# A change to a kernel

A Trainium2 kernel in Tile. Each change is traced through the code before it is run; then its result is given, and at the end why.

## The inputs

From the reference program:

~~~python
D_MODEL = 1024
BATCH = 1
SEQ = 1024
DEPTH = 1
N_BRANCH = 3
MIX_W = D_MODEL // 2
RWKV_HEAD = 64
RWKV_HEADS = MIX_W // RWKV_HEAD
RWKV_DECAY_RANK = 64
RWKV_A_RANK = 64
RWKV_G_RANK = 128
RWKV_GN_EPS = RWKV_HEAD * 1e-5
S5_GROUP = 16
S5_GROUPS = MIX_W // S5_GROUP
S5_STATE = 64
GLA_HEADS = 4
GLA_DV = MIX_W // GLA_HEADS
GLA_DK = GLA_DV // 2
GLA_GATE_RANK = 16
GLA_GATE_NORM = 16.0
GLA_CHUNK = 64
N_MEM = 256
XA_HEADS = 4
XA_HEAD = D_MODEL // XA_HEADS
D_FF = 2816
CONV_W = 3
NORM_EPS = 1e-6
RWKV_SIZES = (MIX_W, MIX_W, MIX_W, RWKV_DECAY_RANK, RWKV_A_RANK, RWKV_G_RANK)
RWKV_COLS = 3 * MIX_W + RWKV_DECAY_RANK + RWKV_A_RANK + RWKV_G_RANK
S5_COLS = MIX_W
GLA_SIZES = (GLA_HEADS * GLA_DK, GLA_HEADS * GLA_DK, MIX_W, GLA_GATE_RANK, MIX_W)
GLA_COLS = 2 * GLA_HEADS * GLA_DK + 2 * MIX_W + GLA_GATE_RANK
GATE_COLS = N_BRANCH * D_MODEL
IN_SIZES = (RWKV_COLS, S5_COLS, GLA_COLS, GATE_COLS)
N_IN = RWKV_COLS + S5_COLS + GLA_COLS + GATE_COLS
~~~

The reference program's inputs, by name, type and shape:

~~~text
x: float32 [1, 1024, 1024]
mem: float32 [1, 256, 1024]
norm_mix: float32 [1, 1024]
w_in: float32 [1, 1024, 6928]
rw_mu: float32 [1, 1792]
rw_w0: float32 [1, 512]
rw_w_up: float32 [1, 64, 512]
rw_a0: float32 [1, 512]
rw_a_up: float32 [1, 64, 512]
rw_g_up: float32 [1, 128, 512]
rw_k_k: float32 [1, 512]
rw_k_a: float32 [1, 512]
rw_r_k: float32 [1, 8, 64]
rw_ln_w: float32 [1, 512]
rw_ln_b: float32 [1, 512]
s5_a_re: float32 [1, 32, 64]
s5_a_im: float32 [1, 32, 64]
s5_b_re: float32 [1, 32, 64, 16]
s5_b_im: float32 [1, 32, 64, 16]
s5_c_re: float32 [1, 32, 16, 64]
s5_c_im: float32 [1, 32, 16, 64]
s5_d: float32 [1, 32, 16]
s5_log_step: float32 [1, 32]
s5_w_glu: float32 [1, 512, 512]
s5_b_glu: float32 [1, 512]
gla_gk_up: float32 [1, 16, 256]
gla_gk_b: float32 [1, 256]
gla_norm: float32 [1, 128]
w_branch: float32 [1, 3, 512, 1024]
w_out: float32 [1, 1024, 1024]
norm_mem: float32 [1024]
norm_xattn: float32 [1, 1024]
xa_wq: float32 [1, 1024, 1024]
xa_wkv: float32 [1, 1024, 2048]
xa_wo: float32 [1, 1024, 1024]
norm_ffn: float32 [1, 1024]
ffn_w_up: float32 [1, 1024, 5632]
ffn_conv: float32 [1, 3, 5632]
ffn_conv_b: float32 [1, 5632]
ffn_w_down: float32 [1, 2816, 1024]
norm_final: float32 [1024]
~~~

## The kernel

This version passes the check below. Parts that the changes do not touch are left out, as marked.

~~~python
import math
from contextlib import ExitStack
import concourse.bass as bass
import concourse.tile as tile
from concourse import mybir
from concourse._compat import with_exitstack
from concourse.masks import make_identity
F32 = mybir.dt.float32
F32R = mybir.dt.float32r
I32 = mybir.dt.int32
AF = mybir.ActivationFunctionType
ALU = mybir.AluOpType
# ... lines 13 to 15 left out
T, D, MW = 1024, 1024, 512
C_RW, C_S5, C_GLA, C_GATE = 0, 1792, 2304, 3856
NFF = 22
# ... lines 19 to 30 left out
class Trunk:
    def __init__(self, ctx, tc, A, out):
        self.ctx, self.tc, self.nc, self.A, self.out = ctx, tc, tc.nc, A, out
        self.wraw = 4
        self.consts = {}
    def pool(self, ctx, name, bufs=1, space=None, side=None):
        if space is None:
            return ctx.enter_context(self.tc.tile_pool(name=name, bufs=bufs, side=side))
        return ctx.enter_context(self.tc.tile_pool(name=name, bufs=bufs, space=space))
    def setup(self):
        nc, ctx, A = self.nc, self.ctx, self.A
# ... lines 42 to 44 left out
        self.psm = self.pool(ctx, "psm", 4, PSUM)
        self.dr = self.pool(ctx, "dram", 1, DRAM)
        self.ident = cp.tile([128, 128], F32, name="ident")
# ... lines 48 to 71 left out
        nc, cp, A = self.nc, self.cp, self.A
# ... lines 73 to 103 left out
        nc, A = self.nc, self.A
# ... lines 105 to 120 left out
    def split(self, hi, lo, src):
        self.nc.scalar.copy(hi, src)
        self.nc.vector.tensor_tensor(lo, src, hi.bitcast(F32), op=ALU.subtract)
    def wunit(self, ap, k, cols):
        raw = self.wp.tile([128, 544], F32, tag="wraw", name="wraw", bufs=self.wraw)
        hi = self.wp.tile([128, 544], F32R, tag="whi", name="whi", bufs=4)
        lo = self.wp.tile([128, 544], F32R, tag="wlo", name="wlo", bufs=4)
# ... lines 128 to 134 left out
        nc.tensor.matmul(ps, lh, rh, start=first, stop=False)
        nc.tensor.matmul(ps, lh, rl, start=False, stop=False)
        nc.tensor.matmul(ps, ll, rh, start=False, stop=last)
    def fm_units(self, wap, KB):
        return [self.wunit(wap[u * 512:(u + 1) * 512, :], 4, 128) for u in range(KB // 4)]
    def fm_block(self, wap, rhs, KB, halves=2, N=512, by_half=False, us=None):
        us = us or self.fm_units(wap, KB)
        ps = self.psd.tile([128, 1024], F32, tag="d", name="ps_fm")
        hk = [(h, u) for h in range(halves) for u in range(KB // 4)]
        for h, u in hk if by_half else sorted(hk, key=lambda x: x[1]):
            w = us[u]
            for k in range(u * 4, u * 4 + 4):
                self.mm3(ps[:, h * 512:h * 512 + N], w[0][:, k % 4, :], w[1][:, k % 4, :],
                         rhs(k, h, 0), rhs(k, h, 1), k == 0, k == KB - 1)
        return ps
    def fm_pair(self, wap, j, rhs, KB):
        ps = self.psd.tile([128, 1024], F32, tag="d", name="ps_fm")
# ... lines 152 to 158 left out
    def tm_block(self, wap, lhs, KB, tts, evac, alt=False):
        n = wap.shape[1]
        ku = 512 // n if n <= 256 else 2 if n <= 272 else 1
        us = [self.wunit(wap[u * ku * 128:(u + 1) * ku * 128, :], ku, n) for u in range(KB // ku)]
        for i in range(0, len(tts), 4):
            part = tts[i:i + 4]
            if alt and i:
                o = [self.psm.tile([128, 512], F32, tag="m", name="ps_tm")[:, :n] for _ in part]
            else:
                ps = [self.psd.tile([128, 1024], F32, tag="d", name="ps_tm") for _ in range(-(-len(part) // 2))]
                o = [ps[j // 2][:, (j % 2) * 512:(j % 2) * 512 + n] for j in range(len(part))]
            for u, w in enumerate(us):
                for j, tt in enumerate(part):
                    for k in range(u * ku, u * ku + ku):
                        self.mm3(o[j], lhs(k, tt, 0), lhs(k, tt, 1), w[0][:, k % ku, :], w[1][:, k % ku, :], k == 0, k == KB - 1)
            for j, tt in enumerate(part):
                evac(tt, o[j])
    def new_T(self, pool, name):
        return {(k, l): pool.tile([128, T], F32R, tag=f"b{k}_{l}", name=f"{name}{k}_{l}") for k in range(8) for l in range(2)}
    def rsqrt_small(self, p, x, scale, eps, n, cols, rows=128):
# ... lines 179 to 184 left out
        for _ in range(3):
# ... lines 186 to 195 left out
    def norm_tile(self, p, xt, rs):
        h = p.tile([128, D], F32, tag="hn", name="hn", bufs=5)
        self.nc.vector.tensor_scalar(h[:], xt, rs, None, op0=ALU.mult)
        return h
    def sumsq(self, p, xt, ss):
        sq = p.tile([128, D], F32, tag="sq", name="sq", bufs=1)
        self.nc.scalar.activation(sq[:], xt, AF.Square, accum_out=ss)
    def to_fm(self, hs, gain, dst, whole=None):
        nc = self.nc
        n = len(hs) * 128
        for k in range(8):
            ps = self.psm.tile([128, 512], F32, tag="m", name="ps_t")
            for i, h in enumerate(hs):
                nc.tensor.transpose(ps[:, i * 128:i * 128 + 128], h[:, k * 128:k * 128 + 128], self.ident[:])
# ... lines 210 to 216 stand in the diff
        with ExitStack() as c2:
            p = self.pool(c2, "nrm")
            def load(src):
                t = p.tile([128, D], F32, tag="xt", name="xt", bufs=8)
                self.nc.sync.dma_start(t[:], src)
                return t
            def scales(xs):
                n = len(xs)
                ss = p.tile([128, 4], F32, tag="ss", name="ss", bufs=2)
                for i, xt in enumerate(xs):
                    self.sumsq(p, xt[:], ss[:, i:i + 1])
                return self.rsqrt_small(p, ss[:, :n], 1 / D, EPS, 3, n)
            def norm(xs, gain, dst):
                rs = scales(xs)
                self.to_fm([self.norm_tile(p, xt[:], rs[:, i:i + 1]) for i, xt in enumerate(xs)], gain, dst)
# ... lines 232 to 240 left out
            for i in range(2):
                self.nc.vector.tensor_scalar(dg[:, i * 128:i * 128 + 128], self.ident[:], self.mrs[:, i:i + 1], None, op0=ALU.mult)
            ps = self.psm.tile([128, 512], F32, tag="m", name="ps_rb")
            self.nc.tensor.matmul(ps[:, :256], ones[:], dg[:], start=True, stop=True)
            self.nc.scalar.copy(self.mrb[:], ps[:, :256])
            xs = []
            def load_x():
                for _ in range(4):
                    xs.append(load(self.A["x"][0, len(xs) * 128:len(xs) * 128 + 128, :]))
            def norm_half(h):
                norm(xs[h * 4:h * 4 + 4], "nmix", lambda k, l: self.hT[k, l][:, h * 512:h * 512 + 512])
# ... lines 252 to 263 left out
    def h_rhs(self, k, h, l):
        return self.hT[k, l][:, h * 512:h * 512 + 512]
    def h_lhs(self, k, tt, l):
        return self.hT[k, l][:, tt * 128:tt * 128 + 128]
    def cmul(self, p, outr, outi, ar, ai, br, bi, shape, eng=None):
        e = eng or self.nc.vector
        t1 = p.tile([128] + shape, F32, tag="cm1", name="cm1")
        t2 = p.tile([128] + shape, F32, tag="cm2", name="cm2")
        e.tensor_tensor(t1[:], ar, br, op=ALU.mult)
        e.tensor_tensor(t2[:], ai, bi, op=ALU.mult)
        e.tensor_tensor(outr, t1[:], t2[:], op=ALU.subtract)
        t3 = p.tile([128] + shape, F32, tag="cm1", name="cm3")
        t4 = p.tile([128] + shape, F32, tag="cm2", name="cm4")
        e.tensor_tensor(t3[:], ar, bi, op=ALU.mult)
        e.tensor_tensor(t4[:], ai, br, op=ALU.mult)
        e.tensor_tensor(outi, t3[:], t4[:], op=ALU.add)
    def exp_exact(self, p, x, n, name):
        v = self.nc.vector
        xc, k, r, q = (p.tile([128, n], F32, name=f"{name}_{i}") for i in "xkrq")
        v.tensor_scalar(xc[:], x, -87.0, 88.0, op0=ALU.max, op1=ALU.min)
        v.tensor_scalar(k[:], xc[:], 1.0 / math.log(2.0), MAGIC, op0=ALU.mult, op1=ALU.add)
        v.tensor_scalar(k[:], k[:], MAGIC, None, op0=ALU.subtract)
# ... lines 286 to 293 left out
        v.tensor_tensor(q[:], q[:], ik[:].bitcast(F32), op=ALU.mult)
        return q
    def s5(self, filler):
# ... lines 297 to 308 stand in the diff
                H = [[p.tile([128, T], F32R, name=f"s5h{b}{l}") for l in range(2)] for b in range(4)]
                for b in range(4):
                    for h in range(2):
                        s = slice(h * 512, h * 512 + 512)
                        self.split(H[b][0][:, s], H[b][1][:, s], YT[b][:, s])
                for j in range(4):
                    ps = self.fm_block(A["s5_w_glu"][0][:, j * 128:j * 128 + 128],
                                       lambda k, h, l: H[k][l][:, h * 512:h * 512 + 512], 4)
                    sg = p.tile([128, T], F32, tag="sg", name="sg", bufs=2)
# ... lines 318 to 324 stand in the diff
        ls = p.tile([48, 2], F32, name="s5ls")
        nc.sync.dma_start(rows[0:16, :], A["s5_a_re"][0].rearrange("(g r) n -> g (r n)", r=2))
        nc.sync.dma_start(rows[16:32, :], A["s5_a_im"][0].rearrange("(g r) n -> g (r n)", r=2))
        nc.sync.dma_start(ls[32:48, :], A["s5_log_step"][0].rearrange("(g r) -> g r", r=2))
        v.tensor_copy(rows[32:48, :].rearrange("p (r n) -> p r n", r=2), ls[32:48, :].unsqueeze(2).to_broadcast([16, 2, 64]))
        ps = self.psm.tile([128, 512], F32, tag="m", name="ps_s5")
        nc.tensor.transpose(ps[:, :48], rows[:, :], ident[:48, :48])
# ... lines 332 to 334 left out
        B = [p.tile([128, 16, 16], F32, name=f"s5b{i}") for i in range(2)]
        C = [p.tile([128, 16, 16], F32, name=f"s5c{i}") for i in range(2)]
        for i, (bn, cn) in enumerate((("s5_b_re", "s5_c_re"), ("s5_b_im", "s5_c_im"))):
            nc.sync.dma_start(B[i][:], A[bn][0].rearrange("g n c -> (g n) c").rearrange("(g q) c -> q g c", q=128))
            cr = p.tile([128, 4, 64], F32, tag=f"hs{i}", name=f"s5cr{i}")
            nc.sync.dma_start(cr[:], A[cn][0].rearrange("g c n -> (g c) n").rearrange("(t q) n -> q t n", q=128))
            ps = self.psm.tile([128, 512], F32, tag="m", name="ps_c")
            for t in range(4):
                nc.tensor.transpose(ps[0:64, t * 128:t * 128 + 128], cr[:, t, :], ident[:])
# ... lines 344 to 347 left out
        dr = p.tile([4, 128], F32, name="s5dr")
        nc.sync.dma_start(dr[:], A["s5_d"][0].rearrange("g c -> (g c)").rearrange("(t q) -> t q", q=128))
        ps = self.psm.tile([128, 512], F32, tag="m", name="ps_d")
        nc.tensor.transpose(ps[:, :4], dr[:], ident[:4, :4])
        v.tensor_copy(dcol[:], ps[:, :4])
        e16 = p.tile([128, 16], F32, name="e16")
        v.tensor_reduce(e16[:], ident[:].rearrange("p (b c) -> p c b", c=16), axis=AX, op=ALU.add)
        N = 16
# ... lines 356 to 363 left out
        v.tensor_scalar(k[:], k[:], MAGIC, None, op0=ALU.subtract)
# ... lines 365 to 375 left out
        pw = lambda i, a, b=None: PW[i][:, :, a] if b is None else PW[i][:, :, a:b]
        v.tensor_tensor(pw(0, 1), mag[:], cs[:], op=ALU.mult)
        v.tensor_tensor(pw(1, 1), mag[:], sn[:], op=ALU.mult)
        nr, den, t1, t2, fr, fi = (f(x) for x in ("nr", "den", "t1", "t2", "fr", "fi"))
# ... lines 380 to 382 left out
        v.tensor_tensor(t2[:], ai, ai, op=ALU.mult)
        v.tensor_tensor(den[:], t1[:], t2[:], op=ALU.add)
        v.reciprocal(den[:], den[:])
        v.tensor_tensor(t1[:], nr[:], ar, op=ALU.mult)
        v.tensor_tensor(t2[:], ni, ai, op=ALU.mult)
        v.tensor_tensor(t1[:], t1[:], t2[:], op=ALU.add)
        v.tensor_tensor(fr[:], t1[:], den[:], op=ALU.mult)
        v.tensor_tensor(t1[:], ni, ar, op=ALU.mult)
        v.tensor_tensor(t2[:], nr[:], ai, op=ALU.mult)
        v.tensor_tensor(t1[:], t1[:], t2[:], op=ALU.subtract)
# ... lines 393 to 395 left out
        self.cmul(p, BB[0][:], BB[1][:], bc(fr[:], 16), bc(fi[:], 16), B[0][:], B[1][:], [16, 16])
# ... lines 397 to 409 left out
        BD = [p.tile([128, 16, 2, 16], F32, name=f"s5bd{i}") for i in range(2)]
        for i in range(2):
# ... lines 412 to 431 stand in the diff
                HS = [p.tile([128, 4, 8, 16], F32, tag=f"hs{i}", name=f"hs{i}") for i in range(2)]
                sh = [128, 4, 8, 16]
# ... lines 434 to 437 left out
                for i in range(2):
                    ps = self.psm.tile([128, 512], F32, tag="m", name="ps_ht")
                    for j in range(4):
                        nc.tensor.transpose(ps[:, j * 128:j * 128 + 128], HS[i][:, j].rearrange("p t c -> p (t c)"), ident[:])
                    nc.scalar.copy(HT[:, i], ps[:].rearrange("p (g j) -> p g j", g=4))
                for jj in range(2):
                    ps = self.psm.tile([128, 512], F32, tag="m", name="ps_in")
                    for j2 in range(2):
                        j = jj * 2 + j2
                        for i in range(2):
                            for r in range(2):
                                o = j2 * 256 + i * 128
                                nc.tensor.matmul(ps[r * 64:r * 64 + 64, o:o + 128], HT[:, i, j, r * 64:r * 64 + 64],
                                                 U[:, (qd * 4 + j) * 2 + r, :], start=True, stop=True)
# ... lines 452 to 455 left out
            gs8 = slice(hf * 8, hf * 8 + 8)
            def step(dst, src, d):
                n = len(range(*dst.indices(128)))
                t1 = p.tile([128, 2, 8, 64], F32, tag="cm1", name="sc1")
                t2 = p.tile([128, 2, 8, 64], F32, tag="cm2", name="sc2")
                xs, xd = X[:, :, :, src], X[:, :, :, dst]
# ... lines 462 to 464 left out
                v.tensor_tensor(t2[:, :, :, :n], X[:, ::-1, :, src], li, op=ALU.mult)
                v.tensor_tensor(t1[:, :, :, :n], t1[:, :, :, :n], t2[:, :, :, :n], op=ALU.add)
# ... lines 467 to 475 left out
            for r in range(2):
                for i in range(2):
                    nc.scalar.copy(S2[i * 64:i * 64 + 64, :, r, :], S[r * 64:r * 64 + 64, i, :, 0:128])
            for qd in range(2):
                g0 = hf * 8 + qd * 4
# ... lines 481 to 484 left out
                ps = self.psm.tile([128, 512], F32, tag="m", name="ps_k")
# ... lines 486 to 491 left out
                qg = hf * 2 + qd
                v.scalar_tensor_tensor(kp[:, 112:128], e16[:], dcol[:, qg:qg + 1], ps[:, 0:16], op0=ALU.mult, op1=ALU.add)
                v.tensor_copy(kp[:, 128:240], ps[:, 16:128])
                nc.sync.dma_start(KD[qg * 8:qg * 8 + 8].rearrange("g c k -> (g c) k"), kp[:])
                M = p.tile([128, 8, 128], F32, tag="m", name="s5m")
                for t in range(8):
                    nc.sync.dma_start(M[t * 16:t * 16 + 16], KD[qg * 8:qg * 8 + 8, :, t * 16:t * 16 + 128].rearrange("g c k -> c g k"))
                G = p.tile([128, 4, 2, 128], F32, tag="s5g", name="s5g")
                for r in range(2):
                    for i in range(2):
                        nc.scalar.copy(G[i * 64:i * 64 + 64, :, r, :],
                                       GA[i][r * 64:r * 64 + 64, :, 1:9, :].rearrange("p g t c -> p g (t c)"))
                for jj in range(2):
                    ps = self.psm.tile([128, 512], F32, tag="m", name="ps_y")
                    for j2 in range(4):
# ... lines 507 to 510 left out
                        nc.tensor.matmul(o, U[:, lg * 2 + r, :], M[:, j * 2 + r, :], start=False, stop=True)
                    c0 = (qd * 4 + jj * 2) * 32
                    nc.scalar.activation(YG[:, :, c0:c0 + 64].rearrange("p t (g c) -> p g t c", c=16),
                                         ps[:].rearrange("p (g t c) -> p g t c", g=4, c=16), AF.Gelu_apprx_tanh)
            for b in range(2):
                for t4 in range(2):
                    ps = self.psm.tile([128, 512], F32, tag="m", name="ps_yt")
                    for t in range(4):
# ... lines 519 to 526 stand in the diff
        self.nc.gpsimd.memset(t[64:128, :, 0:64], 0.0)
        return t
    def decay_scan(self, incl, excl, lw):
        v = self.nc.vector
        v.tensor_tensor_scan(incl[:, ::-1], self.m_scan[:, ::-1], lw[:, ::-1], 0.0, op0=ALU.mult, op1=ALU.add)
        v.tensor_tensor(excl, incl, lw, op=ALU.subtract)
    def gla(self):
        nc, A, v = self.nc, self.A, self.nc.vector
        self.ygla = self.dr.tile([MW, T], F32, name="ygla")
        W = A["w_in"][0]
        with ExitStack() as c1:
# ... lines 538 to 541 left out
            def evac(hp):
                def f(tt, ps):
                    for par in range(2):
                        for h in range(2):
                            eng = nc.scalar.copy if par else v.tensor_copy
                            eng(VS[h * 64:h * 64 + 64, hp, 2 * tt + par, :], ps[par * 64:par * 64 + 64, h * 128:h * 128 + 128])
                    if hp:
                        nc.scalar.copy(gkd[:, tt, :, 0:16], ps[:, 256:272].unsqueeze(1).to_broadcast([128, 3, 16]))
                return f
            c0 = C_GLA + 512
            self.tm_block(W[:, c0:c0 + 256], self.h_lhs, 8, range(8), evac(0), alt=True)
            self.tm_block(W[:, c0 + 256:c0 + 528], self.h_lhs, 8, range(8), evac(1), alt=True)
            gkT = p.tile([96, T], F32R, name="gkT")
            for h in range(2):
                ps = self.psm.tile([128, 512], F32, tag="m", name="ps_gk")
                for i in range(4):
                    nc.tensor.transpose(ps[0:96, i * 128:i * 128 + 128], gkd[:, h * 4 + i].rearrange("p a b -> p (a b)"), self.ident[:])
                g = gkT[:, h * 512:h * 512 + 512]
                nc.scalar.copy(g, ps[0:96, :])
                v.tensor_tensor(g[32:64], ps[32:64, :], g[32:64].bitcast(F32), op=ALU.subtract)
# ... lines 562 to 566 left out
            nc.scalar.copy(gup[:], gur[:])
            v.tensor_tensor(gup[64:96, :], gur[64:96, :], gup[64:96, :].bitcast(F32), op=ALU.subtract)
            QB = self.bd_tile(p, "gqb", 16)
            KB = self.bd_tile(p, "gkb", 16)
            for hp in range(2):
                qk = []
                for i in range(2):
                    ps = self.fm_block(W[:, C_GLA + i * 256 + hp * 128:C_GLA + i * 256 + hp * 128 + 128], self.h_rhs, 8)
# ... lines 575 to 578 left out
                for h in range(2):
                    ps = self.psm.tile([128, 512], F32, tag="m", name="ps_z")
# ... lines 581 to 667 left out
        ps = self.fm_block(self.A["w_in"][0][:, blk * 128:blk * 128 + 128], self.h_rhs, 8)
# ... lines 669 to 671 left out
        nc, A = self.nc, self.A
# ... lines 673 to 685 left out
    def rw1(self, p, after):
        nc, A, v = self.nc, self.A, self.nc.vector
# ... lines 688 to 690 left out
        up = p.tile([128, MW], F32, tag="rsg", name="rw_up")
        nc.sync.dma_start(up[0:64, :], A["rw_w_up"][0])
        nc.sync.dma_start(up[64:128, :], A["rw_a_up"][0])
        raw = p.tile([128, T], F32, tag="rkv0", name="rw_l", bufs=2)
# ... lines 695 to 710 left out
        for pr in range(4):
# ... lines 712 to 717 left out
            for hf in range(2):
# ... lines 719 to 746 left out
                v.scalar_tensor_tensor(f[:], k, self.v("kk", pr), ps[:], op0=ALU.mult, op1=ALU.mult)
# ... lines 748 to 765 left out
                for i, src in enumerate((g, c)):
# ... lines 767 to 769 left out
                    st = p.tile([128, 2, 8, 64], F32, tag="st", name="st", bufs=2)
# ... lines 771 to 791 left out
    def rw_solve(self, p, pp):
# ... lines 793 to 796 left out
        for q in range(2):
            for hb in range(4):
                h, bl = divmod(hb, 2)
                src = self.d_st[0, 2 * pp + q, h * 64 + bl * 32:h * 64 + bl * 32 + 32, :].rearrange("s (c b t) -> c s b t", b=2, t=32)
# ... lines 801 to 811 left out
    def rw2(self, p, p0, fill):
        nc, A, v = self.nc, self.A, self.nc.vector
# ... lines 814 to 841 left out
        for hf in range(2):
            for pr in range(4):
# ... lines 844 to 851 left out
                for h in range(2):
                    s = slice(h * 64, h * 64 + 64)
                    hs = slice(pr * 128 + h * 64, pr * 128 + h * 64 + 64)
                    st = lambda i: self.d_tm[i, ts, hs].rearrange("(c s) f -> s c f", s=64)
# ... lines 856 to 872 left out
        x2 = lambda tl, c: tl[:, c0 + c].rearrange("p x t -> p (x t)")
# ... lines 874 to 879 left out
        ps = prod("vl", lambda c: t["n"][:, c0 + c, :], lambda c: t["x"][:, c0 + c, :])
# ... lines 881 to 883 left out
        ps = prod("w1", lambda c: t["x"][:, c0 + c, :], lambda c: R[0][:, :, c0 + c, :])
# ... lines 885 to 887 left out
        ps = prod("x1", lambda c: t["ak"][:, c0 + c, :], lambda c: t["v"][:, c0 + c, :])
        x1 = tl("x1")
        nc.scalar.copy(x1[:], ps)
        ps = prod("z", lambda c: vl[:, c, :], lambda c: w1[:, c, :])
# ... lines 892 to 894 left out
        ps = prod("qm", lambda c: t["a"][:, c0 + c, :], lambda c: z[:, c, :])
# ... lines 896 to 902 left out
        ps = self.psm.tile([128, 512], F32, tag="m", name="ps_p")
# ... lines 904 to 933 left out
        ps = self.psm.tile([128, 512], F32, tag="m", name="ps_yt")
# ... lines 935 to 939 left out
        ps = self.psm.tile([128, 512], F32, tag="m", name="ps_g2")
# ... lines 941 to 943 left out
    def gate_w(self, i, j):
        c0 = C_GATE + i * D + j * 128
# ... lines 946 to 948 left out
        ps = self.fm_block(self.gate_w(i, j), self.h_rhs, 8, **kw)
        sg = self.st.tile([128, T], F32, tag="st", name="gate", bufs=2)
        nc.scalar.activation(sg[:], ps[:], AF.Sigmoid)
        nc.sync.dma_start(self.d_gate[i, j], sg[:])
    def at(self, n, shape=(512,), dt=F32R):
        return self.ap_.tile([128, *shape], dt, tag=f"a{n}", name=f"a{n}")
    def load_Y(self, src, h, n0):
        Y = {}
        for k in range(4):
            for l in range(2):
                Y[k, l] = self.at(n0 + k * 2 + l)
            raw = self.wp.tile([128, 544], F32, tag="wraw", name="yraw", bufs=self.wraw)
# ... lines 961 to 965 left out
        ps = self.fm_block(self.A["w_branch"][0, i][:, j * 128:j * 128 + 128], lambda k, h, l: Y[h][k, l][:], 4)
        sg = self.st.tile([128, T], F32, tag="st", name="gsg", bufs=2)
# ... lines 968 to 977 left out
    def branch0(self, h, j, Y, hi):
        nc, v = self.nc, self.nc.vector
        ps = self.fm_pair(self.A["w_branch"][0, 0], j, lambda k, l: Y[k, l][:], 4)
        sg = self.st.tile([128, 2, 512], F32, tag="st", name="gsg", bufs=2)
        nc.sync.dma_start(sg[:], self.d_gate[0, j:j + 2, :, h * 512:h * 512 + 512].rearrange("j p t -> p j t"))
        v.tensor_tensor(sg[:], sg[:], ps[:].rearrange("p (j t) -> p j t", j=2), op=ALU.mult)
        for q in range(2):
            v.tensor_tensor(sg[:, q], sg[:, q], self.M[j + q, h][:], op=ALU.add)
            t = self.mg[j + q, h] = (hi(j + q), self.at((j + q) * 2 + h))
            self.split(t[0][:], t[1][:], sg[:, q])
    def kv_k(self, j):
        nc = self.nc
        for q in range(2):
            c = (2 * j + q) * 128
            ps = self.fm_block(self.A["xa_wkv"][0][:, c:c + 128], lambda k, h, l: self.mT[k, l][:], 8, 1, 256)
            o = self.st.tile([128, 256], F32, tag="ko", name="ko", bufs=2)
            nc.vector.tensor_tensor(o[:], ps[:, :256], self.mrb[:], op=ALU.mult)
            nc.gpsimd.dma_start(self.d_k[c:c + 128, :], o[:])
    def kv_v(self, j):
        nc = self.nc
        def evac(tt, ps):
            o = self.st.tile([128, 256], F32, tag="ko", name="vo", bufs=2)
            nc.scalar.mul(o[:], ps, self.mrs[:, tt:tt + 1])
            nc.gpsimd.dma_start(self.d_v[tt * 128:tt * 128 + 128, j * 256:j * 256 + 256], o[:])
        self.tm_block(self.A["xa_wkv"][0][:, D + j * 256:D + j * 256 + 256],
                      lambda k, tt, l: self.mT[k, l][:, tt * 128:tt * 128 + 128], 8, range(2), evac)
    def bt(self, k, l, h, dt=F32R):
        return self.bp.tile([128, 512], dt, tag=f"b{k}_{l}_{h}", name=f"b{k}_{l}_{h}")
    def proj(self, wap, src, h, cb):
        v = self.nc.vector
        cs = slice(cb * 512, cb * 512 + 512)
        def evac(tt, ps):
            with self.tc.high_priority(300):
                v.tensor_tensor(self.x[tt][:, cs], ps, self.x[tt][:, cs], op=ALU.add)
        self.tm_block(wap[:, cs], lambda k, tt, l: src[k, h][l][:, (tt % 4) * 128:(tt % 4) * 128 + 128], 8,
                      range(h * 4, h * 4 + 4), evac)
    def xt(self, n, name):
        return self.xp[n // 6].tile([128, D], F32, tag=f"x{n}", name=name)
    def spill_x(self, h):
        for tt in range(h * 4, h * 4 + 4):
            self.nc.gpsimd.dma_start(self.d_x[tt * 128:tt * 128 + 128, :], self.x[tt][:])
    def norm_x(self, gain, h, hT, whole=None):
        nc, p = self.nc, self.tp
        for k in range(8):
            for l in range(2):
                hT[k, l, h] = self.bt(k, l, h)
        for g in range(2):
            ss = p.tile([128, 2], F32, tag="ss", name="ss", bufs=2)
            hs = []
            for i in range(2):
                hn = p.tile([128, D], F32, tag="hn", name="hn", bufs=2)
                nc.scalar.activation(hn[:], self.x[h * 4 + g * 2 + i][:], AF.Square, accum_out=ss[:, i:i + 1])
                hs.append(hn)
            rs = self.rsqrt_small(p, ss[:], 1 / D, EPS, 2, 2)
# ... lines 1032 to 1038 stand in the diff
            t = [self.at(h * 16 + (j + q) * 2 + l) for l in range(2)]
            self.split(t[0][:], t[1][:], ps[:, q * 512:q * 512 + 512])
            self.q[j + q, h] = t
    def attend(self, hd, h):
# ... lines 1043 to 1047 left out
        for t, src in ((kh, self.d_k[hd * 256:hd * 256 + 256, :]), (vh, self.d_v[:, hd * 256:hd * 256 + 256])):
            raw = self.wp.tile([128, 544], F32, tag="wraw", name="kraw", bufs=self.wraw)
            nc.sync.dma_start(raw[:, :512].rearrange("p (k c) -> p k c", k=2), src.rearrange("(k p) c -> p k c", p=128))
            self.split(t[0][:], t[1][:], raw[:, :512])
        q = [self.q[2 * hd + kb, h] for kb in range(2)]
        pp = [self.psm.tile([128, 512], F32, tag="m", name=f"ps_pt{kb}") for kb in range(2)]
        for i in range(2):
            ps = self.psm.tile([128, 512], F32, tag="m", name="ps_sc")
# ... lines 1056 to 1069 left out
            for i2 in range(2):
                c = (i * 2 + i2) * 128
                for kb in range(2):
                    nc.tensor.transpose(pp[kb][:, c:c + 128], pr[:, i2, kb * 128:kb * 128 + 128], self.ident[:])
        for kb in range(2):
            self.split(PT[kb][0][:], PT[kb][1][:], pp[kb][:])
        for db in range(2):
            ps = self.psm.tile([128, 512], F32, tag="m", name="ps_ov")
            for kb in range(2):
                ds = slice(kb * 256 + db * 128, kb * 256 + db * 128 + 128)
                self.mm3(ps[:], vh[0][:, ds], vh[1][:, ds], PT[kb][0][:], PT[kb][1][:], kb == 0, kb == 1)
# ... lines 1081 to 1116 stand in the diff
        w = self.A["ffn_w_up"][0]
        a = {}
        for i, j in ((0, 0), (1, 0), (1, 1), (0, 1)):
            if (i, j) in ((0, 0), (1, 0)):
                t = self.bt(2 * i + b % 2, 0, 1, F32)
            else:
                t = self.wp.tile([128, 544], F32, tag="wraw", name="wraw", bufs=self.wraw)
# ... lines 1124 to 1135 stand in the diff
        lo = self.wp.tile([128, 544], F32R, tag="wlo", name="wlo", bufs=4)
        with self.tc.high_priority(200):
            self.split(hi[:, :512], lo[:, :512], w)
        for k in range(4):
            s = slice(k * 128, k * 128 + 128)
            t = B[name, k]
# ... lines 1142 to 1148 stand in the diff
        def conv(b, i, src, c, cv, parts=((0, T),)):
            cw = lambda tap: cv[:, tap * 44 + i * NFF + b:tap * 44 + i * NFF + b + 1]
            for t0, t1 in parts:
                nc.scalar.activation(c[:, t0:t1], src[:, t0:t1], AF.Identity, bias=cw(3), scale=cw(2))
                for d in (1, 2):
                    t = max(t0, d)
                    v.scalar_tensor_tensor(c[:, t:t1], src[:, t - d:t1 - d], cw(2 - d), c[:, t:t1], op0=ALU.mult, op1=ALU.add)
        def finish(b, cs):
            nc.scalar.activation(cs[0][:], cs[0][:], AF.Silu)
            v.tensor_tensor(cs[0][:], cs[0][:], cs[1][:], op=ALU.mult)
            nc.gpsimd.dma_start(self.d_act[b * 128:b * 128 + 128, :], cs[0][:])
        cs = []
# ... lines 1161 to 1171 stand in the diff
            v.tensor_copy(cvn[:], self.cv[:])
# ... lines 1173 to 1182 stand in the diff
                self.wino_product(q[:, :512], a["a11"], B, "b11", True, False)
                p1 = p.tile([128, 512], F32, tag="p1", name="p1")
                nc.scalar.copy(p1[:], q[:, :512])
# ... lines 1186 to 1198 stand in the diff
                v.tensor_tensor(u[1][:, half[1]], qb, u3[:], op=ALU.add)
                st[b] += (u2,)
            def end(b):
                a, q, u, u2 = st.pop(b)
                qa, qb = q[:, :512], q[:, 512:]
                self.wino_product(qa, a["a22"], B, "t4", False, True)
                nc.scalar.copy(u[1][:, half[0]], qa)
                self.wino_product(qb, a["s4"], B, "b22", False, True)
                v.tensor_tensor(u[0][:, half[1]], qb, u2[:], op=ALU.add)
                cs = []
                for i in range(2):
                    c = self.xt(4 * (b % 2) + 2 + i, f"c{i}")
                    conv(b, i, u[i], c, cvn)
# ... lines 1212 to 1220 stand in the diff
    def ffn_down(self):
        nc, A, v = self.nc, self.A, self.nc.vector
# ... lines 1223 to 1229 stand in the diff
            gf = [p.tile([128, 512], F32, name=f"gf{q}") for q in range(2)]
            for q in range(2):
                nc.sync.dma_start(gf[q][:], A["norm_final"][q * 512:q * 512 + 512].partition_broadcast(128))
            ss = p.tile([128, 2, 8], F32, name="ss")
            x = [self.xt(tt, f"x{tt}") for tt in range(8)]
            w = lambda b, ch: A["ffn_w_down"][0][b * 128:b * 128 + 128, ch * 512:ch * 512 + 512]
            def load(b, h):
                raw = self.wp.tile([128, 544], F32, tag="wraw", name="araw", bufs=self.wraw)
                nc.sync.dma_start(raw[:, :512], self.d_act[b * 128:b * 128 + 128, h * 512:h * 512 + 512])
                t = [f() for f in places[b]]
                self.split(t[0][:], t[1][:], raw[:, :512])
                return t
            def mm(o, act, u, i, b):
                s = slice(i * 128, i * 128 + 128)
                self.mm3(o, act[0][:, s], act[1][:, s], u[0][:, 0, :], u[1][:, 0, :], b == 0, b == NFF - 1)
# ... lines 1245 to 1260 left out
            for h in range(2):
                act = {}
                for ch in range(2):
                    if ch:
                        o = [self.psm.tile([128, 512], F32, tag="m", name="ps_dn")[:] for _ in range(4)]
                    else:
                        ps = [self.psd.tile([128, 1024], F32, tag="d", name="ps_dn") for _ in range(2)]
                        o = [ps[i // 2][:, (i % 2) * 512:(i % 2) * 512 + 512] for i in range(4)]
                    last = h + ch == 2
                    n = NFF - len(spare) if last else NFF
# ... lines 1271 to 1276 left out
                    if last:
                        us = {}
                        for b in range(n, NFF):
                            raw = self.wp.tile([128, 544], F32, tag="wraw", name="wraw", bufs=self.wraw)
                            nc.sync.dma_start(raw[:, :512], w(b, ch))
                            t = [f() for f in spare[b - n]]
                            self.split(t[0][:], t[1][:], raw[:, :512])
                            us[b] = [y[:].unsqueeze(1) for y in t]
                    for i in range(4):
                        for b in range(n, NFF):
# ... lines 1287 to 1292 left out
    def run(self):
        nc, A = self.nc, self.A
# ... lines 1295 to 1298 left out
        self.st = self.pool(right, "st", side="right")
# ... lines 1300 to 1322 left out
        def ly(n, src, h, n0):
            Y[n, h] = self.load_Y(src, h, n0)
        early, late = [], []
        for i, src in ((1, self.ys5), (2, self.ygla)):
            early.append(lambda i=i, src=src: [ly(i, src, h, 16 + h * 8) for h in range(2)])
            early += [lambda i=i, j=j: self.branch(i, j, [Y[i, 0], Y[i, 1]]) for j in range(8)]
        late.append(lambda: ly(0, self.yrw, 0, 16))
        late += [lambda j=j: self.branch0(0, j, Y[0, 0], lambda b: self.at(24 + b)) for j in range(0, 8, 2)]
        rw2 = ExitStack()
# ... lines 1332 to 1345 left out
        self.x = [self.xt(tt, f"x{tt}") for tt in range(8)]
        for tt in range(8):
            nc.sync.dma_start(self.x[tt][:], A["x"][0, tt * 128:tt * 128 + 128, :])
        self.bp = self.pool(self.ctx, "B")
# ... lines 1350 to 1355 left out
        mid = ExitStack()
        self.tp = self.pool(mid, "tmp")
        hT, self.q, self.o = {}, {}, {}
        self.norm_x("nxa", 0, hT)
        for cb in range(2):
            self.proj(A["w_out"][0], self.mg, 1, cb)
        self.norm_x("nxa", 1, hT)
        for j in range(0, 8, 2):
            self.query(hT, 0, j)
        self.conv_consts()
        for j in range(0, 8, 2):
            with self.tc.high_priority(60):
                self.attend(j // 2, 0)
            self.query(hT, 1, j)
        for j in range(4):
            with self.tc.high_priority(60):
                self.attend(j, 1)
            if j % 2:
# ... lines 1374 to 1391 stand in the diff
_INS = ["x", "mem", "norm_mix", "w_in", "rw_mu", "rw_w0", "rw_w_up", "rw_a0", "rw_a_up", "rw_g_up",
        "rw_k_k", "rw_k_a", "rw_r_k", "rw_ln_w", "rw_ln_b", "s5_a_re", "s5_a_im", "s5_b_re", "s5_b_im",
# ... lines 1394 to 1401 left out
    arrays, A = {}, {}
# ... lines 1403 to 1405 left out
        A[name] = nc.dram_tensor(f"in_{name}", a.shape, mybir.dt.from_np(a.dtype), kind="ExternalInput").ap()
# ... lines 1407 to 1411 left out
~~~

## The check

Each version is built for the chip and then run in the instruction-level simulator with its race detector on. The run must end, and the outputs must be finite and agree with the reference within bounds. A version can fail by a data race, a semaphore race, a deadlock, NaN or inf, wrong values, a read of memory that it has not written, or a refusal by the build. The simulator fills memory that was never written with NaN and refuses most reads of bytes that still belong to an earlier tile. Tile gives a tile its slot at its first write; tiles of one tag take their slots in the order in which the code first writes them, while other ready work may be reordered; a deadlock over slots is found when the kernel is built.

## Change 1, to the kernel above

~~~diff
--- before.py
+++ after.py
@@ -210,7 +210,7 @@
             g = self.v(gain, k)
             nc.scalar.mul(dst(k, 0), ps[:, :n], g)
             nc.vector.scalar_tensor_tensor(dst(k, 1), ps[:, :n], g, dst(k, 0).bitcast(F32), op0=ALU.mult, op1=ALU.subtract)
-            if whole and whole(k) is not None:
+            if whole:
                 nc.scalar.mul(whole(k), ps[:, :n], g)
     def start(self, pool):
         self.hT = self.new_T(pool, "hT")
@@ -297,12 +297,13 @@
         nc, A, v = self.nc, self.A, self.nc.vector
         self.ys5 = self.dr.tile([MW, T], F32, name="ys5")
         KD = self.dr.tile([32, 16, 240], F32, name="s5_k")
+        UD = self.dr.tile([MW, 8, 128], F32, name="s5_u")
         with ExitStack() as c1:
             po = self.pool(c1, "s5o")
             YT = [po.tile([128, T], F32, name=f"s5yt{b}") for b in range(4)]
             with ExitStack() as c2:
                 p = self.pool(c2, "s5p")
-                self.s5_states(p, YT, KD)
+                self.s5_states(p, YT, KD, UD)
                 filler()
             with ExitStack() as c2:
                 p = self.pool(c2, "s5g")
@@ -318,7 +319,7 @@
                     nc.scalar.activation(sg[:], ps[:], AF.Sigmoid, bias=self.v("bglu", j))
                     v.tensor_tensor(sg[:], sg[:], YT[j][:], op=ALU.mult)
                     nc.gpsimd.dma_start(self.ys5[j * 128:j * 128 + 128, :], sg[:])
-    def s5_states(self, p, YT, KD):
+    def s5_states(self, p, YT, KD, UD):
         nc, A, v = self.nc, self.A, self.nc.vector
         ident = self.ident
         rows = p.tile([48, 128], F32, tag="kp", name="s5rows")
@@ -412,20 +413,21 @@
             nc.gpsimd.memset(BD[i][:], 0.0)
             for r in range(2):
                 nc.scalar.copy(BD[i][r * 64:r * 64 + 64, :, r, :], BB[i][r * 64:r * 64 + 64])
-        V = p.tile([128, 16, 8, 16], F32, name="s5v")
         U = p.tile([128, 16, 128], F32, name="s5u")
         S = p.tile([128, 2, 8, 129], F32, name="s5s")
         v.memset(S[:, :, :, 0:1], 0.0)
         YG = p.tile([128, 8, 256], F32, name="s5yg")
         for hf in range(2):
-            def evac(tt, ps):
-                (nc.scalar.copy if tt % 2 else v.tensor_copy)(V[:, :, 7 - tt, :], ps.rearrange("p (g c) -> p g c", c=16))
-            self.tm_block(A["w_in"][0][:, C_S5 + hf * 256:C_S5 + hf * 256 + 256], self.hT8, 8, range(8), evac)
-            for q in range(4):
-                ps = self.psm.tile([128, 512], F32, tag="m", name="ps_u")
-                for j in range(4):
-                    nc.tensor.transpose(ps[:, j * 128:j * 128 + 128], V[:, q * 4 + j].rearrange("p t c -> p (t c)"), ident[:])
-                (nc.scalar.copy if q % 2 else v.tensor_copy)(U[:, q * 4:q * 4 + 4, :], ps[:].rearrange("p (g j) -> p g j", g=4))
+            for b in range(2):
+                c0 = hf * 256 + b * 128
+                ps = self.fm_block(A["w_in"][0][:, C_S5 + c0:C_S5 + c0 + 128], self.h_rhs, 8)
+                up = p.tile([128, 8, 128], F32, tag="s5up", name="s5up", bufs=2)
+                for h in range(2):
+                    eng = (nc.scalar.copy, v.tensor_copy)[h]
+                    eng(up[:, ::-1, h * 64:h * 64 + 64], ps[:, h * 512:h * 512 + 512].rearrange("p (j t) -> p t j", t=8))
+                nc.gpsimd.dma_start(UD[c0:c0 + 128], up[:])
+                for t in range(8):
+                    nc.sync.dma_start(U[t * 16:t * 16 + 16, b * 8:b * 8 + 8, :], UD[c0:c0 + 128, t, :].rearrange("(g c) j -> c g j", c=16))
             for qd in range(2):
                 g0 = hf * 8 + qd * 4
                 gs = slice(g0, g0 + 4)
@@ -519,8 +521,6 @@
                         nc.tensor.transpose(ps[:, t * 128:t * 128 + 128], YG[:, t4 * 4 + t, b * 128:b * 128 + 128], ident[:])
                     dst = YT[hf * 2 + b][:].rearrange("p (j t) -> p t j", t=8)[:, t4 * 4:t4 * 4 + 4, :]
                     (nc.scalar.copy if t4 else v.tensor_copy)(dst, ps[:].rearrange("p (t j) -> p t j", t=4))
-    def hT8(self, k, tt, l):
-        return self.hT[k, l][:].rearrange("p (j t) -> p t j", t=8)[:, tt, :]
     def bd_tile(self, p, name, n):
         t = p.tile([128, n, 128], F32, name=name)
         self.nc.gpsimd.memset(t[0:64, :, 64:128], 0.0)
@@ -1032,7 +1032,7 @@
             for i, hn in enumerate(hs):
                 nc.vector.tensor_scalar(hn[:], self.x[h * 4 + g * 2 + i][:], rs[:, i:i + 1], None, op0=ALU.mult)
             self.to_fm(hs, gain, lambda k, l: hT[k, l, h][:, g * 256:g * 256 + 256],
-                       whole and (lambda k: whole[k][:, g * 256:g * 256 + 256] if k in whole else None))
+                       whole and (lambda k: whole(k)[:, g * 256:g * 256 + 256].bitcast(F32)))
     def query(self, hT, h, j):
         ps = self.fm_pair(self.A["xa_wq"][0], j, lambda k, l: hT[k, l, h][:], 8)
         for q in range(2):
@@ -1081,36 +1081,28 @@
             t = [self.at(h * 16 + (2 * hd + db) * 2 + l) for l in range(2)]
             self.split(t[0][:], t[1][:], ps[:])
             self.o[2 * hd + db, h] = t
-    def wino_inputs(self, h3, b12):
+    def wino_inputs(self, h3, raw):
         nc, v = self.nc, self.nc.vector
         B = {}
-        with ExitStack() as c2:
-            p = self.pool(c2, "tf")
-            f = lambda n, bufs: p.tile([128, 512], F32, tag=n, name=n, bufs=bufs)
-            tt = lambda o, a, b, op: v.tensor_tensor(o, a, b, op=op)
-            at = lambda t: t[:].bitcast(F32)
-            def put(name, i, k, src, sign=1.0):
-                t = B[name, k] = [self.at(i * 8 + k * 2 + l) for l in range(2)]
-                if sign > 0:
-                    self.split(t[0][:], t[1][:], src)
+        at = lambda t: t[:].bitcast(F32)
+        for k in range(4):
+            for i in range(2):
+                for j in range(2):
+                    B[f"b{i + 1}{j + 1}", k] = [h3[k + 4 * i, l, j] for l in range(2)]
+            t = {n: [self.at(i * 8 + k * 2 + l) for l in range(2)] for i, n in ((1, "t2"), (2, "n1"), (3, "t3"))}
+            t["t4"] = [raw[0, 0, k], raw[1, 0, k]]
+            sums = (("n1", at(raw[0, 0, k]), at(raw[0, 1, k]), ALU.subtract), ("t2", at(raw[1, 1, k]), at(t["n1"][1]), ALU.add),
+                    ("t3", at(raw[1, 1, k]), at(raw[0, 1, k]), ALU.subtract), ("t4", at(t["t2"][1]), at(raw[1, 0, k]), ALU.subtract))
+            for n, x, y, op in sums:
+                v.tensor_tensor(at(t[n][1]), x, y, op=op)
+            for n, *_ in sums:
+                hi, lo = t[n]
+                if n == "t2":
+                    nc.scalar.mul(hi[:], at(lo), -1.0)
+                    v.scalar_tensor_tensor(lo[:], at(lo), -1.0, at(hi), op0=ALU.mult, op1=ALU.subtract)
                 else:
-                    nc.scalar.mul(t[0][:], src, -1.0)
-                    v.scalar_tensor_tensor(t[1][:], src, -1.0, at(t[0]), op0=ALU.mult, op1=ALU.subtract)
-            for k in range(4):
-                b11, b21, b22 = ([h3[kk, l, h] for l in range(2)] for kk, h in ((k, 0), (k + 4, 0), (k + 4, 1)))
-                B["b11", k], B["b21", k], B["b22", k] = b11, b21, b22
-                n1, f22, t3, t2, t4 = f("n1", 2), f("f22", 1), f("t3", 1), f("t2", 2), f("t4", 1)
-                tt(n1[:], at(b11[0]), b12[k], ALU.subtract)
-                tt(n1[:], n1[:], at(b11[1]), ALU.add)
-                tt(f22[:], at(b22[0]), at(b22[1]), ALU.add)
-                tt(t2[:], f22[:], n1[:], ALU.add)
-                put("t2", 1, k, t2[:], -1.0)
-                put("n1", 0, k, n1[:])
-                tt(t3[:], f22[:], b12[k], ALU.subtract)
-                put("t3", 2, k, t3[:])
-                tt(t4[:], t2[:], at(b21[0]), ALU.subtract)
-                tt(t4[:], t4[:], at(b21[1]), ALU.subtract)
-                put("t4", 3, k, t4[:])
+                    self.split(hi[:], lo[:], at(lo))
+                B[n, k] = t[n]
         return B
     def wino_weights(self, p, b):
         nc, v = self.nc, self.nc.vector
@@ -1124,12 +1116,14 @@
             c = (i * NFF + b) * 128
             nc.sync.dma_start(t[:, :512].rearrange("p (k c) -> p k c", k=4), w[j * 512:j * 512 + 512, c:c + 128].rearrange("(k p) c -> p k c", p=128))
             a[f"a{i + 1}{j + 1}"] = t[:, :512]
+        return a
+    def wino_sums(self, p, a):
+        v = self.nc.vector
         with self.tc.high_priority(200):
             for n, x, y in (("s1", "a21", "a22"), ("s2", "s1", "a11"), ("s3", "a11", "a21"), ("s4", "s2", "a12")):
                 t = p.tile([128, 512], F32, tag=n, name=n)
                 v.tensor_tensor(t[:], a[x], a[y], op=ALU.add)
                 a[n] = t[:]
-        return a
     def wino_product(self, ps, w, B, name, first, last):
         nc = self.nc
         hi = self.wp.tile([128, 544], F32R, tag="whi", name="whi", bufs=4)
@@ -1142,7 +1136,7 @@
             nc.tensor.matmul(ps, hi[:, s], t[0][:], start=first and k == 0, stop=False, skip_group_check=True)
             nc.tensor.matmul(ps, hi[:, s], t[1][:], start=False, stop=False, skip_group_check=True)
             nc.tensor.matmul(ps, lo[:, s], t[0][:], start=False, stop=last and k == 3, skip_group_check=True)
-    def ffn(self, hT, b12):
+    def ffn(self, hT, raw):
         nc, A, v = self.nc, self.A, self.nc.vector
         self.d_act = self.dr.tile([NFF * 128, T], F32, name="d_act")
         rhs = lambda k, h, l: hT[k, l, h][:]
@@ -1161,11 +1155,10 @@
         for i in range(2):
             blk = i * NFF
             ps = self.fm_block(A["ffn_w_up"][0][:, blk * 128:blk * 128 + 128], rhs, 8, by_half=True)
-            c = self.xt(2 + i, "c")
+            c = self.xt(6 + i, "c")
             conv(0, i, ps, c, self.cv, ((0, 512), (512, T)))
             cs.append(c)
         finish(0, cs)
-        B = self.wino_inputs(hT, b12)
         with ExitStack() as c2:
             p = self.pool(c2, "ws")
             cvn = p.tile([128, 176], F32, name="cvn")
@@ -1173,10 +1166,13 @@
             for tap in range(3):
                 s = slice(tap * 44 + NFF, tap * 44 + 2 * NFF)
                 v.tensor_scalar(cvn[:, s], self.cv[:, s], -1.0, None, op0=ALU.mult)
+            B = self.wino_inputs(hT, raw)
             half = (slice(0, 512), slice(512, T))
             st = {}
-            def begin(b):
+            def begin(b, sums=True):
                 a = self.wino_weights(p, b)
+                if sums:
+                    self.wino_sums(p, a)
                 q = self.psd.tile([128, 1024], F32, tag="d", name="ps_q")
                 d = self.psm.tile([128, 512], F32, tag="m", name="ps_2")
                 u = [self.xt(4 * (b % 2) + i, f"u{i}") for i in range(2)]
@@ -1186,13 +1182,17 @@
                 self.wino_product(d[:], a["a12"], B, "b21", True, True)
                 v.tensor_tensor(u[0][:, half[0]], d[:], p1[:], op=ALU.add)
                 st[b] = a, q, u
+            def differences(b):
+                a, q, u = st[b]
+                self.wino_product(q[:, 512:], a["s1"], B, "n1", True, False)
             def middle(b):
                 a, q, u = st[b]
                 qa, qb = q[:, :512], q[:, 512:]
                 self.wino_product(qa, a["s2"], B, "t2", False, False)
                 u2 = p.tile([128, 512], F32, tag="u2", name="u2")
                 nc.scalar.copy(u2[:], qa)
-                self.wino_product(qb, a["s1"], B, "n1", True, False)
+                if b > 1:
+                    differences(b)
                 self.wino_product(qa, a["s3"], B, "t3", False, False)
                 u3 = p.tile([128, 512], F32, tag="u3", name="u3")
                 nc.scalar.copy(u3[:], qa)
@@ -1212,9 +1212,13 @@
                     cs.append(c)
                 finish(b, cs)
             begin(1)
+            begin(2, False)
+            differences(1)
             for b in range(1, NFF):
                 middle(b)
-                if b + 1 < NFF:
+                if b == 1:
+                    self.wino_sums(p, st[2][0])
+                elif b + 1 < NFF:
                     begin(b + 1)
                 end(b)
         self.ffn_down()
@@ -1223,7 +1227,7 @@
         order = [(0, k, l) for k in range(8) for l in range(2)]
         b_at = lambda k, l, h: lambda: self.bt(k, l, h)
         places = [[b_at(k, l, 0) for l in range(2)] for k in range(8)]
-        places += [[(lambda n=i * 8 + k * 2 + l: self.at(n)) for l in range(2)] for i in (1, 0, 2, 3) for k in range(4)]
+        places += [[(lambda n=i * 8 + k * 2 + l: self.at(n)) for l in range(2)] for i in (1, 2, 3, 0) for k in range(4)]
         spare = places[NFF:] + [[b_at(k, l, 1) for l in range(2)] for k in range(8)]
         with ExitStack() as c2:
             p = self.pool(c2, "dn")
@@ -1374,18 +1378,16 @@
                 self.proj(A["xa_wo"][0], self.o, 0, j // 2)
         h3 = {}
         self.d_x = self.dr.tile([T, D], F32, name="d_x")
-        self.norm_x("nffn", 0, h3)
+        raw = {(i, 0, k): self.at(k * 2 + i) for k in range(4) for i in range(2)}
+        self.norm_x("nffn", 0, h3, lambda k: raw[k // 4, 0, k % 4])
         self.spill_x(0)
         for cb in range(2):
             self.proj(A["xa_wo"][0], self.o, 1, cb)
-        b12 = {}
-        for k in range(0, 4, 2):
-            t = self.xt(k // 2, "b12").rearrange("p (k t) -> p k t", k=2)
-            b12[k], b12[k + 1] = t[:, 0], t[:, 1]
-        self.norm_x("nffn", 1, h3, b12)
+        raw.update({(i, 1, k): self.xt(k, "raw")[:, i * 512:i * 512 + 512].bitcast(F32R) for k in range(4) for i in range(2)})
+        self.norm_x("nffn", 1, h3, lambda k: raw[k // 4, 1, k % 4])
         self.spill_x(1)
         mid.close()
-        self.ffn(h3, b12)
+        self.ffn(h3, raw)
 @with_exitstack
 def trunk_kernel(ctx, tc, A, out):
     Trunk(ctx, tc, A, out).run()
~~~

### Trace

1. The hunks, in order.
 - `to_fm`: the guard becomes `if whole:`.
 - `s5`: new DRAM tile `UD` [512, 8, 128], passed to `s5_states`.
 - `s5_states`: `V` (8192 B a partition) goes. `s5up` comes (2 x 4096 B). The token-major projection and its transposes become `fm_block`, two copies, a store and eight loads into `U`.
 - `hT8` is removed.
 - `norm_x`: `whole` becomes a function, and its result is sliced and bitcast.
 - `wino_inputs`: the scratch pool `tf` goes. Sums are formed in tags `a8..a31` and in `raw`.
 - `wino_weights` is split, with `wino_sums` separate.
 - `ffn`: block 0 uses `xt(6+i)`, inputs are formed inside pool `ws`, and `begin`/`differences`/`middle` are reordered.
 - `ffn_down`: `places` order becomes (1, 2, 3, 0).
 - `run`: `raw` replaces `b12`, in tags `a0..a7` and `x0..x3`.

2. Does the new U have the old layout? The old code put token j*8+tt at `V[:, :, 7 - tt, :]`, with j on the partition, then transposed it. So U[(7-tt)*16+c, g, j] held it. Now the copy writes `up[:, ::-1, h*64:h*64+64]` from `"p (j t) -> p t j"`. For h=0, t=0, j=0, row 7, column 0 receives token 0. For h=1, t=7, j=63, row 0, column 127 receives token 1023. The load for t fills partitions t*16..t*16+15 and groups b*8..b*8+7 from `UD[c0:c0+128, t, :]`, with channel g*16+c. For hf=1, b=1, c0=384 and the rows end at 512. Layout and bounds agree.

3. Is each operand of that path legal? ScalarE and VectorE read PSUM, and both write SBUF. The two halves of `ps` are separate banks. The DMAs move float32 between SBUF and DRAM. The destination's partitions come only from dim 0 (16 of them), and the last dim is a contiguous 512 B. A DRAM read that follows a DRAM write is not ordered by its queue (the Trainium skill's DMA page asks for the completion semaphore). `UD` is a pool tile, so its accesses are traced and the wait is generated, on gpsimd's store as on the eight sync loads. The full 128 partitions of `U` are covered by 8 x 16. Space is 8192 B out and 8192 B in, so nothing grows.

4. Does the `whole` guard break other callers? `norm` and `query`'s `norm_x` pass no `whole`. The expression `whole and (...)` gives None, and the branch is skipped. With `nffn`, k runs 0..7 and `raw[k // 4, h, k % 4]` exists for every k. No printed line other than the removed one uses `hT8`.

5. Are the h=0 raw tiles free to write? `self.at(k * 2 + i)` takes a0..a7, each tag once. Their last holders are `self.o[., 0]`, at index (2*hd+db)*2+l. Both `proj(..., self.o, 0, j // 2)` calls (j=1 and j=3) stand before `norm_x("nffn", 0, ...)`. Nothing written later is needed by those reads. This closes.

6. The h=1 raw tiles come from a comprehension: `raw.update({(i, 1, k): self.xt(k, "raw")[:, i * 512:i * 512 + 512].bitcast(F32R) for k in range(4) for i in range(2)})`. The call `self.xt(k, "raw")` stands inside the value, so it runs for every (k, i), eight times. `xt` is `return self.xp[n // 6].tile([128, D], F32, tag=f"x{n}", name=name)`, with no cache. For k=0 this gives tile P0 (i=0, columns 0..511) and a different tile Q0 (i=1, columns 512..1023), both of tag `x0`. The same holds for x1, x2 and x3. The removed code called `xt` once per tile and sliced the result twice.

7. Can P0 and Q0 be live together? First writes: `norm_x("nffn", 1, ...)` with g=0 writes `whole(0)` = `raw[0, 1, 0]` (P0) at k=0, and `raw[1, 1, 0]` (Q0) at k=4. With one slot for `x0`, Q0's write waits until P0 is released, that is, after all of P0's accessors. Those accessors include:
 - the g=1 write at k=0, which stands after Q0's g=0 write in the code but does not depend on it by data;
 - `wino_inputs`: `("n1", raw[0,0,k] - raw[0,1,k])`;
 - `("t3", at(raw[1, 1, k]), at(raw[0, 1, k]), ALU.subtract)`.
 The last one reads P0 and Q0 in one instruction. It needs Q0's write, Q0's write needs P0's release, and P0's release needs this instruction. That is a cycle which no reordering breaks.

8. Does tag `x0` have one slot? The line that makes `self.xp` is left out. `pool` defaults to `bufs=1`, and `xt` passes no `bufs`. Double buffering of u and c is done by hand, with `self.xt(4 * (b % 2) + i, ...)` and `4 * (b % 2) + 2 + i`. That is the form for one slot per tag. Eight tags of 4096 B make 32 KiB already. With two slots the cycle would vanish, but no printed line points that way.

9. Are the sums in `wino_inputs` right otherwise? raw[0,0]=b11, raw[0,1]=b12, raw[1,0]=b21, raw[1,1]=b22. n1 = b11-b12, t2 = b22+n1, t3 = b22-b12 and t4 = t2-b21, as before. All four sums precede any split. t2 is negated only after t4 has read it. t4's high part overwrites raw[0,0,k] after n1's read. `h3[k, l, 1]` for k<4 sits in `B["b12"]`, but no printed product names b12, so the weights may reuse tags b0_0_1..b3_0_1. The values close.

10. Do the new `begin(2, False)` and `differences(1)` exceed slots? By b%2, b=1 takes b1_0_1 and b3_0_1, and b=2 takes b0_0_1 and b2_0_1. Each takes two `wraw`, four in all, which matches `self.wraw = 4`. The q tiles take two `d` slots. The psd line is left out, but the passing loop also began b+1 before `end(b)` and held two. s1..s4 of b=2 come after `middle(1)`. s4 of b=1 is read in `end(1)`, and that read does not depend on the new sums. In q, `differences(1)` starts the bank of columns 512..1023, and b11 started the other bank. For b=1 `middle` skips its own call, and for b=2..21 `if b > 1` runs it. Each group is started once.

11. Tags elsewhere: block 0's c in x6/x7 follows the release of self.x[6] and self.x[7] through `spill_x(1)`. u of b=2 in x0/x1 waits for the raw readers. `places` still names a8..a31 and a0..a7 once each.

12. Weighing: the S5 path, the sums and the block order hold. The fault is the doubled `xt(k, "raw")`: two tiles of one tag, both needed by the t3 subtraction, met on every schedule and found when slots are given at build. No simulation would be reached. The remaining doubt is the unprinted `xp` slot count. The forecast is a slot deadlock in the build.

Verdict before the run: it deadlocks (chance of passing: 6 in 100).

### Result

The version deadlocked.

~~~text
DeadlockException: Deadlock detected!
Tile wraw_14490 (needed by I-14491, InstDMACopy from kernel.py::1117) is waiting for a slot of tag 'wraw' (without tag= or offset=, a tile's tag is its name) of pool 'w' (bufs=4); all of that tag's slots are held by wraw_14229, wraw_14231, wraw_14284, wraw_14286.
Tile b0_0_1_14280 (needed by I-14281, InstDMACopy from kernel.py::1117) is waiting for a slot of tag 'b0_0_1' (without tag= or offset=, a tile's tag is its name) of pool 'B' (bufs=1); all of that tag's slots are held by b0_0_1_13842.
Tile b1_0_1_14225 (needed by I-14226, InstDMACopy from kernel.py::1117) is waiting for a slot of tag 'b1_0_1' (without tag= or offset=, a tile's tag is its name) of pool 'B' (bufs=1); all of that tag's slots are held by b1_0_1_13844.
Tile b2_0_1_14282 (needed by I-14283, InstDMACopy from kernel.py::1117) is waiting for a slot of tag 'b2_0_1' (without tag= or offset=, a tile's tag is its name) of pool 'B' (bufs=1); all of that tag's slots are held by b2_0_1_13846.
Tile b3_0_1_14227 (needed by I-14228, InstDMACopy from kernel.py::1117) is waiting for a slot of tag 'b3_0_1' (without tag= or offset=, a tile's tag is its name) of pool 'B' (bufs=1); all of that tag's slots are held by b3_0_1_13848.
Tile raw_13835 (needed by I-13910, InstActivation from kernel.py::214) is waiting for a slot of tag 'x0' of pool 'x0' (bufs=1); all of that tag's slots are held by raw_13834.
Tile raw_13837 (needed by I-13916, InstActivation from kernel.py::214) is waiting for a slot of tag 'x1' of pool 'x0' (bufs=1); all of that tag's slots are held by raw_13836.
Tile raw_13839 (needed by I-13922, InstActivation from kernel.py::214) is waiting for a slot of tag 'x2' of pool 'x0' (bufs=1); all of that tag's slots are held by raw_13838.
Tile raw_13841 (needed by I-13928, InstActivation from kernel.py::214) is waiting for a slot of tag 'x3' of pool 'x0' (bufs=1); all of that tag's slots are held by raw_13840.
[cut]
~~~

## Trying a fix

Steps 6 and 7 found it: tag `x0` has `bufs=1`, held by raw_13834 while raw_13835 waits at line 214, and `x1` to `x3` repeat the pair. Waits on `wraw` and `b0_0_1` to `b3_0_1` follow. The message is cut. One `xt` call per k is needed.

~~~diff
--- before.py
+++ after.py
@@ -1384,5 +1384,6 @@
         for cb in range(2):
             self.proj(A["xa_wo"][0], self.o, 1, cb)
-        raw.update({(i, 1, k): self.xt(k, "raw")[:, i * 512:i * 512 + 512].bitcast(F32R) for k in range(4) for i in range(2)})
+        wide = [self.xt(k, "raw") for k in range(4)]
+        raw.update({(i, 1, k): wide[k][:, i * 512:i * 512 + 512].bitcast(F32R) for k in range(4) for i in range(2)})
         self.norm_x("nffn", 1, h3, lambda k: raw[k // 4, 1, k % 4])
         self.spill_x(1)
~~~

Four tiles replace eight, one in each single slot, and both halves of a tile serve the `t3` subtraction. Space does not grow. `u` and `c` of block 2 take `x0` to `x3` after the readers in `wino_inputs`. What remains is a second fault that the first one hid: the early `begin(2, False)`, the float32 writes into float32r tiles, or the new path through `UD`. None shows in the printed lines, so a pass is likely. Chance of passing: 83 in 100.

The patched version was refused by the build.

~~~text
DOES NOT COMPILE: [INTERNAL_ERROR] [NCC_INLA001] Unhandled exception with message: === BIR verification failed ===
Reason: Instruction output is consumed by FP32r matmult I-14328 but is not rounded to FP32r
Instruction: I-14155
Opcode: TensorTensor
Instruction Source: (TensorTensor: I-14155)Source Kernel "kernel:"File "kernel.py",line 1097
Output index: 0
Argument AP:
Access Pattern: [[512,128],[1,512]]
Offset: 0
Memory Location: {a17_14152}@SB<0,49984>(128x2048)#Internal DebugInfo: <a17_14152||[128, 512]>
[cut]
~~~

### A second try, on top of the first

The deadlock is gone and its cause was right; a fault that it hid now shows. I-14155, line 1097, is `v.tensor_tensor(at(t[n][1]), x, y, op=op)`. Its output a17_14152 has index 2 * 8 + 0 * 2 + 1, the `n1` low part of k = 0. The float32 view leaves that write unrounded, and matmul I-14328 reads the tile. The later rounded split into `lo` does not satisfy the build. The sums of `t2`, `t3` and `t4` share the slip, and so do the `a0` to `a7` tiles, which `to_fm` fills through a float32 view before `t4` turns them into operands. The message is cut after one instruction. A rounded sum would lose the low part, so the exact values need float32 tiles of their own. The tags `s1` to `s4` of pool `ws` are idle there.

~~~diff
--- before.py
+++ after.py
@@ -1033,5 +1033,5 @@
                 nc.vector.tensor_scalar(hn[:], self.x[h * 4 + g * 2 + i][:], rs[:, i:i + 1], None, op0=ALU.mult)
             self.to_fm(hs, gain, lambda k, l: hT[k, l, h][:, g * 256:g * 256 + 256],
-                       whole and (lambda k: whole(k)[:, g * 256:g * 256 + 256].bitcast(F32)))
+                       whole and (lambda k: whole(k)[:, g * 256:g * 256 + 256]))
     def query(self, hT, h, j):
         ps = self.fm_pair(self.A["xa_wq"][0], j, lambda k, l: hT[k, l, h][:], 8)
@@ -1082,5 +1082,5 @@
             self.split(t[0][:], t[1][:], ps[:])
             self.o[2 * hd + db, h] = t
-    def wino_inputs(self, h3, raw):
+    def wino_inputs(self, p, h3, raw):
         nc, v = self.nc, self.nc.vector
         B = {}
@@ -1090,17 +1090,17 @@
                 for j in range(2):
                     B[f"b{i + 1}{j + 1}", k] = [h3[k + 4 * i, l, j] for l in range(2)]
-            t = {n: [self.at(i * 8 + k * 2 + l) for l in range(2)] for i, n in ((1, "t2"), (2, "n1"), (3, "t3"))}
-            t["t4"] = [raw[0, 0, k], raw[1, 0, k]]
-            sums = (("n1", at(raw[0, 0, k]), at(raw[0, 1, k]), ALU.subtract), ("t2", at(raw[1, 1, k]), at(t["n1"][1]), ALU.add),
-                    ("t3", at(raw[1, 1, k]), at(raw[0, 1, k]), ALU.subtract), ("t4", at(t["t2"][1]), at(raw[1, 0, k]), ALU.subtract))
+            t = {n: [self.at(i * 8 + k * 2 + l) for l in range(2)] for i, n in ((1, "t2"), (2, "n1"), (3, "t3"), (0, "t4"))}
+            s = {n: p.tile([128, 512], F32, tag=g, name=g) for n, g in (("n1", "s1"), ("t2", "s2"), ("t3", "s3"), ("t4", "s4"))}
+            sums = (("n1", raw[0, 0, k][:], raw[0, 1, k][:], ALU.subtract), ("t2", raw[1, 1, k][:], s["n1"][:], ALU.add),
+                    ("t3", raw[1, 1, k][:], raw[0, 1, k][:], ALU.subtract), ("t4", s["t2"][:], raw[1, 0, k][:], ALU.subtract))
             for n, x, y, op in sums:
-                v.tensor_tensor(at(t[n][1]), x, y, op=op)
+                v.tensor_tensor(s[n][:], x, y, op=op)
             for n, *_ in sums:
                 hi, lo = t[n]
                 if n == "t2":
-                    nc.scalar.mul(hi[:], at(lo), -1.0)
-                    v.scalar_tensor_tensor(lo[:], at(lo), -1.0, at(hi), op0=ALU.mult, op1=ALU.subtract)
+                    nc.scalar.mul(hi[:], s[n][:], -1.0)
+                    v.scalar_tensor_tensor(lo[:], s[n][:], -1.0, at(hi), op0=ALU.mult, op1=ALU.subtract)
                 else:
-                    self.split(hi[:], lo[:], at(lo))
+                    self.split(hi[:], lo[:], s[n][:])
                 B[n, k] = t[n]
         return B
@@ -1167,5 +1167,5 @@
                 s = slice(tap * 44 + NFF, tap * 44 + 2 * NFF)
                 v.tensor_scalar(cvn[:, s], self.cv[:, s], -1.0, None, op0=ALU.mult)
-            B = self.wino_inputs(hT, raw)
+            B = self.wino_inputs(p, hT, raw)
             half = (slice(0, 512), slice(512, T))
             st = {}
@@ -1379,5 +1379,5 @@
         h3 = {}
         self.d_x = self.dr.tile([T, D], F32, name="d_x")
-        raw = {(i, 0, k): self.at(k * 2 + i) for k in range(4) for i in range(2)}
+        raw = {(i, 0, k): self.at(k * 2 + i, dt=F32) for k in range(4) for i in range(2)}
         self.norm_x("nffn", 0, h3, lambda k: raw[k // 4, 0, k % 4])
         self.spill_x(0)
@@ -1385,5 +1385,5 @@
             self.proj(A["xa_wo"][0], self.o, 1, cb)
         wide = [self.xt(k, "raw") for k in range(4)]
-        raw.update({(i, 1, k): wide[k][:, i * 512:i * 512 + 512].bitcast(F32R) for k in range(4) for i in range(2)})
+        raw.update({(i, 1, k): wide[k][:, i * 512:i * 512 + 512] for k in range(4) for i in range(2)})
         self.norm_x("nffn", 1, h3, lambda k: raw[k // 4, 1, k % 4])
         self.spill_x(1)
~~~

No tile that a matmul reads is now written through a float32 view on these paths. The scratch shares tags of 2048 B that `wino_sums` already has, so space does not grow. The `t4` tiles wait in `a0` to `a7` for float32 holders whose last readers are the sums of the same k, and those sums wait for no `t4` tile of that k. Still open are the values, the early start of block 2 and the path through `UD`, none yet simulated. They weigh little against a pass. Chance of passing: 84 in 100.

The patched version passed the check.

The run confirms both causes: with four wide tiles the slots suffice, and with float32 scratch the build accepts the operands; the patched version was not run on a chip. It cures both faults. It gives up the sums formed in the operands' own tiles, and the sums of the next k, and those of block 1, now wait for the shared `s1` to `s4`. The first forecast's "None shows in the printed lines" was false: `at(t[n][1])` is printed. No run tested the `a0` to `a7` hunk alone.

## Why change 1 failed

Two rules decide, one for each fault. A tile's slot is freed only after every access to it, so two tiles of a one-slot tag can never meet in one instruction; this is Tile's rule, and the build applies it. The removed `b12` code called `xt` once per tile and sliced it twice, which kept it safe.

The second rule is the build's: the output of an arithmetic instruction, such as this `TensorTensor`, whose tile feeds an FP32r matmul must be rounded to FP32r. It refused the sum although a rounded split writes the same tile before the matmul. Before the change the sums stood in the float32 tiles of pool `tf`, and only the splits wrote the operands.

On a chip. The build stops while the instructions are being ordered, so no program exists and nothing reaches a chip.

The trace in hindsight. Steps 6 and 7 decided the first fault. Step 8 rested on the left-out line that makes `self.xp` and inferred one slot per tag, which the message settled. Step 9 traced the values but not the dtype of each write, so step 12's "the sums" "hold" did not survive the second build: their arithmetic stands, their float32 writes into operand tiles do not. Step 10 also leaned on the left-out `psd` line and on the old loop's order. The `wraw` wait does not contradict its count of four: the four slots are held, and the waiting tile is a fifth, needed later in the code. The patched version passed with that block order and the `UD` path unchanged.

To carry over. When a change fills a dictionary by comprehension with slices of pool tiles, count how often the allocating call runs. Then check whether two tiles of a one-slot tag are read by one instruction, or are otherwise both needed before the first is released. When a change writes exact values into tiles that a float32r matmul reads later, check the dtype of every write to those tiles, not only of the last one.
